# A change to a kernel

A Trainium2 kernel in raw Bass. Each change is traced through the code before it is run; then its result is given, and at the end why.

## The inputs

From the reference program:

~~~python
D_MODEL = 1024
BATCH = 1
SEQ = 1024
DEPTH = 1
GRID_W = 64
EPS = 1e-6
D_MIX = D_MODEL
NA_HEAD_DIM = 64
NA_WIDTH = D_MIX // 2
NA_HEADS = NA_WIDTH // NA_HEAD_DIM
NA_KH = 8
NA_KW = 16
DN_HEAD_DIM = 128
DN_WIDTH = D_MIX - NA_WIDTH
DN_HEADS = DN_WIDTH // DN_HEAD_DIM
DN_CONV = 5
DN_CHUNK = 64
IN_SIZES = (NA_WIDTH,) * 4 + (DN_WIDTH,) * 4 + (DN_HEADS,) * 4
D_IN = sum(IN_SIZES)
CHUNK = 64
Q_BLOCK = 128
SB_HEADS = 8
SB_HEAD_DIM = D_MODEL // SB_HEADS
SB_WIDTH = SB_HEADS * SB_HEAD_DIM
RET_HEADS = 4
RET_KEY_DIM = D_MODEL // RET_HEADS
RET_VAL_DIM = D_MODEL // RET_HEADS
RET_QK_WIDTH = RET_HEADS * RET_KEY_DIM
RET_WIDTH = RET_HEADS * RET_VAL_DIM
ROPE_BASE = 10000.0
SPLIT_SIZES = (SB_WIDTH, SB_WIDTH, SB_WIDTH, SB_WIDTH,
               RET_QK_WIDTH, RET_QK_WIDTH, RET_WIDTH, RET_WIDTH,
               D_MODEL, D_MODEL)
IN_COLS = sum(SPLIT_SIZES)
SPLIT_POINTS = tuple(int(v) for v in np.cumsum(SPLIT_SIZES)[:-1])
_drawn_inputs = setup_inputs
def setup_inputs(seed=0):
    out = dict(first_inputs(seed))
    for name, value in second_inputs(seed + 1).items():
        if name != "x":
            out[name + "_2"] = value
    return out
def setup_inputs(seed=0):
    import zlib
    import numpy as np
    out = dict(_drawn_inputs(seed))
    spreads = {}
    factors = {'norm_w': 3.753,
     'qk_gain_q': 8.0,
     'qk_gain_k': 8.0,
     'rpb': 41.444,
     'dn_norm_w': 16.819,
     'b_merge_2': 64.0,
     'sb_q_gain_2': 64.0,
     'sb_k_gain_2': 64.0,
     'ret_out_gain_2': 33.24,
     'norm_gain_2': 4.203}
    for name, (base, spread) in spreads.items():
        noise = np.random.default_rng([zlib.crc32(name.encode()), seed]).standard_normal(out[name].shape)
        drawn = base * np.exp(spread * noise) if base else spread * noise
        out[name] = __import__('jax').numpy.asarray(drawn.astype(out[name].dtype))
    for name, factor in factors.items():
        out[name] = (out[name] * factor).astype(out[name].dtype)
    return out
~~~

## The kernel

This version passes the check below. Parts that the changes do not touch are left out, as marked.

~~~python
import numpy as np
import concourse.bass as bass
from concourse import mybir
from concourse.alu_op_type import AluOpType as ALU
from contextlib import ExitStack
F32 = mybir.dt.float32
F32R = mybir.dt.float32r
ACT = mybir.ActivationFunctionType
AX = mybir.AxisListType
EPS = 1e-6
NEG = -1.0e30
class Queue:
    def __init__(self, sem, chained, clock, tail):
        self.sem, self.chained = sem, chained
# ... lines 15 to 20 left out
    def put(self, fn, after=(), sig=True, free=False, cost=100.0):
        waits = []
        start = max([self.t] + [self.clock.get((id(m), v), 0.0) for m, v in after])
        self.t = start + cost
        own = [(self.sem, self.own[0])] if self.chained and not free and self.own[0] else []
        for sem, v in [*after, *own]:
            if self.seen.get(id(sem), 0) < v:
                self.seen[id(sem)] = v
                waits.append((sem, v))
        self.items.append((waits, fn, sig))
        if sig:
            self.n += 1
            self.own[0] = self.n
            self.clock[(id(self.sem), self.n)] = self.t + self.tail
        if self.chained:
            self.clock["side"] = max(self.clock.get("side", 0.0), self.t + self.tail)
        return (self.sem, self.n)
    def last(self):
        return (self.sem, self.n)
    def play(self, eng):
        for waits, fn, sig in self.items:
            best = {}
            for sem, v in waits:
                if id(sem) not in best or best[id(sem)][1] < v:
                    best[id(sem)] = (sem, v)
            for sem, v in best.values():
                eng.wait_ge(sem, v)
            ins = fn(eng)
            if sig is True:
                ins.then_inc(self.sem, 1)
            elif sig:
                ins.then_inc(sig, 16)
class Slot:
    def __init__(self, sem):
        self.sem, self.n = sem, 0
    def token(self):
        return (self.sem, self.n)
def build(nc, x, norm_w, w_in, gq, gk, rpb, conv_w, a_log, dt_bias, dn_w, w_out,
# ... lines 59 to 61 left out
    with ctx:
        def sb(name, shape, dt=F32):
# ... lines 64 to 66 left out
        def scratch(name, shape):
            return nc.dram_tensor(name, shape, F32, kind="Internal").ap()
# ... lines 69 to 77 left out
        NRAW = 4
        RAW = sb("RAW", [128, NRAW, 512])
        TM = sb("TM", [128, 3, 4096])
        WKW = 11184
        WK = sb("WK", [128, WKW])
# ... lines 83 to 92 left out
        pool = Queue(semaphore("s_pool"), True, clock, 100.0)
# ... lines 94 to 97 left out
                n *= d
            return n
        slots = []
        def slot(name):
            s = Slot(semaphore(name))
# ... lines 103 to 109 stand in the diff
            p = i.shape[0]
            b = i.base_partition() if callable(i.base_partition) else i.base_partition
            idn = ident[b:b + p, b:b + p] if p < 128 else ident
            return pe.put(lambda e: e.transpose(o, i, idn), after, sig, cost=60)
        def af(o, i, func, after=(), par=False, **kw):
            return act.put(lambda e: e.activation(o, i, func, **kw), after, free=par, cost=70 + 0.83 * width(o))
        def tt(q, o, a, b, op, after=()):
            c = 150 + 160 * width(o) if op == ALU.pow else 70 + (1.04 if q is dve else 2.4) * width(o)
            return q.put(lambda e: e.tensor_tensor(o, a, b, op), after, cost=c)
# ... lines 119 to 123 left out
        def stt(o, a, s, b, op0, op1, after=()):
            return dve.put(lambda e: e.scalar_tensor_tensor(out=o, in0=a, scalar=s, in1=b, op0=op0, op1=op1), after,
                           cost=70 + 1.04 * width(o))
        def red(o, i, op, after=(), axis=AX.X):
            return dve.put(lambda e: e.tensor_reduce(o, i, axis, op), after, cost=70 + 1.04 * width(i))
        def recip(o, i, after=()):
            return dve.put(lambda e: e.reciprocal(o, i), after, cost=70 + 6.3 * width(o))
        def mset(q, o, v, after=()):
            return q.put(lambda e: e.memset(o, v), after)
        def dma(q, s, o, i, after=()):
            if q is sp:
                sp.put(lambda e: e.dma_start(o, i), after, s.sem)
                sp.n -= 1
            else:
                kept = q.own[0]
                q.put(lambda e: e.dma_start(o, i), after, s.sem)
                q.n -= 1
                q.own[0] = kept
            s.n += 16
            clock[(id(s.sem), s.n)] = q.t + 2000.0 + width(o) * 128 * 4 / 200.0
            return s.token()
# ... lines 145 to 157 left out
        nw2 = keep.take(8)
# ... lines 159 to 165 left out
        def x_load(t):
            dma(sp, c_x[t], TM[:, 1 + t // 4, (t % 4) * 1024:(t % 4 + 1) * 1024], x[t * 128:(t + 1) * 128, :])
# ... lines 168 to 181 left out
        def rsqrt(cols, n, after=()):
# ... lines 183 to 189 left out
        w2_segs = w_in2.rearrange("r (s c) -> r s c", c=1024)
        def add_block(width, src, gain=None):
            blocks.append((width, src, gain))
        na_order = ["na0", "na1", "gates", "dn0", "na2", "dn1", "dn2", "na3", "dn3", "dz"]
        for b in na_order:
            n = int(b[-1]) if b[-1].isdigit() else 0
            if b == "gates":
                add_block(16, lambda k: w_in[k * 128:(k + 1) * 128, 4096:4112], nw)
            elif b == "dz":
                add_block(512, lambda k: w_segs[k * 128:(k + 1) * 128, 7, :], nw)
            elif b[:2] == "na":
                add_block(512, lambda k, p=n: w_segs[k * 128:(k + 1) * 128, 0:4, p * 128:(p + 1) * 128], nw)
            else:
# ... lines 203 to 218 stand in the diff
        tiles = [(b, k) for b in range(len(blocks)) for k in range(8)]
        c_raw = [slot(f"c_raw{i}") for i in range(NRAW)]
        raw_free = [[] for _ in range(NRAW)]
        wh_free = [[] for _ in range(NSLOT)]
        ready = {}
        prepped = [0]
        loaded = [0]
        def load_next():
# ... lines 227 to 230 left out
            width, src, _ = blocks[b]
# ... lines 232 to 237 left out
        def prep_next():
# ... lines 239 to 242 left out
            width, _, gain = blocks[b]
            r, w = RAW[:, n % NRAW, 0:width], WH[:, n % NSLOT, :]
            arrived = (c_raw[n % NRAW].sem, 16 * (n // NRAW + 1))
# ... lines 246 to 257 left out
        for _ in range(NRAW):
# ... lines 259 to 286 left out
        def spawn(g):
            side.append(Stream(g))
        def pump(idle=False):
            ran = [s.step() for s in list(side)]
            if idle and not any(ran):
                later = [s.wake for s in side if s.wake > pe.t]
                assert later, "streams wait for each other"
                pe.t = min(later)
# ... lines 295 to 302 stand in the diff
        mb = [0]
        mfree = [[] for _ in range(8)]
        ring_banks = list(range(8))
        open_bank = [None]
        def next_bank():
# ... lines 308 to 311 left out
        def use_banks(banks, after=()):
# ... lines 313 to 316 left out
        def token_groups(consume, after_tile, width=512):
            b = cur[0]
            cur[0] += 1
            assert blocks[b][0] == width
            while prepped[0] < 8 * b + 8:
                prep_next()
            for t in range(8):
                tile_tokens = after_tile(t)
                open_bank[0] = m = next_bank()
                ps = bank(m, width)
                for k in range(8):
                    n = 8 * b + k
                    w = WH[:, n % NSLOT, :]
                    aft = [ready[n]]
                    if k == 0:
                        aft += mfree[m] + tile_tokens
                    hh, hl = HH[:, k, t * 128:(t + 1) * 128], HL[:, k, t * 128:(t + 1) * 128]
                    mm(ps, hh, w[:, 0:width], k == 0, False, after=aft)
                    mm(ps, hh, w[:, 512:512 + width], False, False)
                    tok = mm(ps, hl, w[:, 0:width], False, k == 7, sig=(k == 7 or t == 7))
                    if t == 7:
                        wh_free[n % NSLOT] = [tok]
                        prep_next() if prepped[0] < 8 * b + 16 and prepped[0] - NSLOT < 8 * b + k + 1 else None
                    pump()
                mfree[m] = consume(t, ps, tok)
                open_bank[0] = None
                if t < 7 and prepped[0] < 8 * b + 8 + NSLOT - 8:
                    prep_next()
        def channel_groups(consume, after_tile):
# ... lines 346 to 350 left out
            for c in range(3):
                for th in range(2):
                    open_bank[0] = m = next_bank()
                    ps = bank(m)
# ... lines 355 to 374 left out
        def to_stationary(t, src, after):
            dst = slice(t * 128, (t + 1) * 128)
            for half_ in range(2):
                m = next_bank()
                ps = bank(m)
# ... lines 380 to 390 left out
        def staged(t):
            while t not in ht:
                pump(True)
            return [ht[t]]
        act.put(lambda e: e.preload_act_table_set("natural_log_exp_and_others"), sig=False)
        ht = {}
        tm_free = [[] for _ in range(3)]
        use_banks(list(range(6)))
        def norm_in():
            for t in range(8):
                X = TM[:, 1 + t // 4, (t % 4) * 1024:(t % 4 + 1) * 1024]
                s = af(PS[:, 3072:4096], X, ACT.Square, after=[c_x[t].token()], accum_out=ss[:, 112 + t:113 + t])
                r = rsqrt((112 + t, 113 + t), 1024, after=[s])
                a = ts(dve, X, X, rs[:, 112 + t:113 + t], None, ALU.mult, after=[r])
                yield
                tm_free[1] = tm_free[2] = [to_stationary(t, X, [a])]
                yield "next"
        spawn(norm_in())
        for i_ in range(8):
# ... lines 410 to 417 stand in the diff
        area = Area(DNFIX, WKW - 512)
        tri = area.take(256).rearrange("p (d c) -> p d c", d=2)
        onesq = area.take(128)
        dnw = area.take(128)
        cw = area.take(60).rearrange("p (g j) -> p g j", j=5)
        cst = area.take(16)
# ... lines 424 to 436 stand in the diff
        kT = area.take(1024)
        S = [area.take(576) for _ in range(2)]
        PT = [area.take(640) for _ in range(2)]
        acc = area.take(2)
        nm = area.take(2)
# ... lines 442 to 444 left out
        stg = [area.take(512) for _ in range(3)]
        assert area.at <= DNFIX
        c_tab = [slot("c_tab0"), slot("c_tab1")]
        c_mix = [slot(f"c_mix{i}") for i in range(3)]
        w_start = []
        tab_free = [[], []]
        def load_table(h):
            T = tab[h % 2]
            tok = None
            for ro in range(2):
                src = rpb[h, 1 - ro:15 - ro, :, :].rearrange("j w c -> w j c")
                tok = dma(pool, c_tab[h % 2], T[ro * 64:(ro + 1) * 64, 0:14, :], src, after=tab_free[h % 2])
            F = T[:, 0:14, :]
            for ro in range(2):
                Fh = T[ro * 64:(ro + 1) * 64, 0:14, :]
                a = pool.put(lambda e, Fh=Fh: e.affine_select(
                    out=Fh[:, :, 0:48], in_=Fh[:, :, 0:48], pattern=[[0, 14], [1, 48]], compare_op=ALU.is_ge,
                    fill=NEG, base=8, channel_multiplier=-1), [tok])
                a = pool.put(lambda e, Fh=Fh: e.affine_select(
                    out=Fh[:, :, 16:64], in_=Fh[:, :, 16:64], pattern=[[0, 14], [-1, 48]], compare_op=ALU.is_ge,
                    fill=NEG, base=7 - 16, channel_multiplier=1))
            a = pool.put(lambda e: e.tensor_copy(T[:, 14:23, :], T[:, 2:11, :]))
            a = mset(pool, T[64:128, 14, :], NEG)
            a = mset(pool, T[0:64, 22, :], NEG)
            return a
        def transposed(dst, src, gain, after, bk, free):
            for g in range(2):
                for j in range(4):
                    tok = tr(bank(bk)[:, j * 128:(j + 1) * 128], src(g * 4 + j), after=[*after, *free], sig=(j == 3))
                if gain is None:
                    free = [af(dst[:, g * 512:(g + 1) * 512], bank(bk), ACT.Copy, after=[tok])]
                else:
                    free = [af(dst[:, g * 512:(g + 1) * 512], bank(bk), ACT.Copy, after=[tok, t_gain], scale=gain)]
                yield free
        def exp_ln_set():
            act.put(lambda e: e.preload_act_table_set("natural_log_exp_and_others"), sig=False, cost=1300)
        def silu_in_place(z, e, after=()):
            a = af(z, z, ACT.Silu, after=after)
            if e:
# ... lines 484 to 491 stand in the diff
            qk = B[:, :, 0:256].rearrange("p t (g d) -> p t g d", d=64)
            c0 = (p % 3) * 32
            r = rsqrt((c0, c0 + 32), 64, after=[ev])
            sc = rs[:, c0:c0 + 32].rearrange("p (t g) -> p t g", g=4)
            for t in range(8):
                a = tt(dve, qk[:, t], qk[:, t], sc[:, t].unsqueeze(2).to_broadcast([128, 4, 64]), ALU.mult, after=[r])
            yield
            while p and not (done.get(("na", p - 1, 0)) and done.get(("na", p - 1, 1))):
                yield "idle"
            free = [*state.get("pt_free0", []), *state["pe_na"][0], *state["pe_na"][1]]
            for dst, o, g in ((qT, 0, naq), (kT, 128, nak)):
                for f in transposed(dst, lambda t, o=o: B[:, t, o:o + 128], g, [a, *w_start], 4, free):
# ... lines 504 to 509 left out
        def na_head(p, buf, h):
            B = TM[:, buf, :].rearrange("p (t c) -> p t c", c=512)
# ... lines 512 to 516 left out
            T = tab[h]
# ... lines 518 to 523 left out
            for i in range(8):
# ... lines 525 to 534 left out
                b = dve.put(lambda e, Sb=Sb, nk=nk, tb=tb, c0=c0: e.tensor_tensor_reduce(
                    out=Sb[:, 0:nk], in0=PS[:, c0:c0 + nk], in1=tb, scale=-1.0, scalar=3.0e38, op0=ALU.add,
                    op1=ALU.min, accum_out=nm[:, h:h + 1]), [tok, tok_tab, *state.get(key("s"), []), *state.get(key("e"), [])],
                    cost=70 + 1.04 * nk)
# ... lines 539 to 577 left out
        def na_consume(buf, p):
            B = TM[:, buf, :].rearrange("p (t c) -> p t c", c=512)
            def f(t, ps, tok):
                a = af(B[:, t, :], ps, ACT.Copy, after=[tok, *tm_free[buf]])
                q = B[:, t, 0:256]
                tt(dve, sqt, q, q, ALU.mult, after=[a, *w_start])
                c0 = (p % 3) * 32 + t * 4
                red(ss[:, c0:c0 + 4], sqt.rearrange("p (g d) -> p g d", d=64), ALU.add)
                return [a]
            return f
# ... lines 588 to 599 left out
        def gates_side(tok):
# ... lines 601 to 624 left out
            ps = bank(m)
# ... lines 626 to 644 left out
        dn_st = {}
        def transposed_ring(dst, src, after):
            for g in range(2):
# ... lines 648 to 650 left out
                a = af(dst[:, g * 512:(g + 1) * 512], bank(m), ACT.Copy, after=[tok])
                mfree[m] = [a]
                yield a
        def load_raw(h, RB, after):
            R = RB.rearrange("p (g t) -> p g t", t=1028)
            mset(pool, R[:, :, 0:2], 0.0, after=after)
            pad = mset(pool, R[:, :, 1026:1028], 0.0)
            return [pad, dma(pool, c_r[h % 2], R[:, :, 2:1026], dnr_d[h], after=[*after, *spilled[("dn", h)]])]
        def dn_prepare(h, RB, raw, after):
# ... lines 660 to 665 stand in the diff
                for j in range(1, 5):
                    a = stt(C[:, c, :], R[:, c, j:j + 1024], w[:, j:j + 1], C[:, c, :], ALU.mult, ALU.add, after=[a])
                    yield
            s = silu_in_place(C, True, after=[a])
            yield
            qt = RB[:, 0:1024].rearrange("p (t c) -> p t c", c=128)
            kt0 = RB[:, 1024:2048].rearrange("p (t c) -> p t c", c=128)
            e = RB[:, 2048:3072].rearrange("p (t c) -> p t c", c=128)
            kt = TM[:, ob, 2048:3072].rearrange("p (t c) -> p t c", c=128)
            vt = TM[:, ob, 3072:4096].rearrange("p (t c) -> p t c", c=128)
            for c, dst in ((0, qt), (1, kt0), (2, vt)):
                for f in transposed_ring(dst.rearrange("p t c -> p (t c)"), lambda t, c=c: C[:, c, t * 128:(t + 1) * 128], [s]):
                    yield
            for n, src in ((0, qt), (1, kt0)):
                b = af(e, src, ACT.Square, after=[dve.last()])
                yield
                a = red(ss[:, 96 + n * 8:104 + n * 8], e, ALU.add, after=[b])
                yield
            a = rsqrt((96, 112), 1.0, after=[a])
            yield
            a = ts(dve, rs[:, 96:104], rs[:, 96:104], 128.0 ** -0.5, None, ALU.mult, after=[a])
            a = tt(dve, qt, qt, rs[:, 96:104].unsqueeze(2).to_broadcast([128, 8, 128]), ALU.mult)
            a = tt(dve, kt, kt0, rs[:, 104:112].unsqueeze(2).to_broadcast([128, 8, 128]), ALU.mult, after=[f])
            yield
            for c, src in ((0, qt), (1, kt)):
                for f in transposed_ring(C[:, c, :], lambda t, src=src: src[:, t, :], [a]):
                    yield
            dn_st[("in", h)] = [f, a]
            done[("prep", h)] = True
        def prepare_first():
            while not done.get(("naw", 1)) or not done.get(("naw", 2)):
                yield "idle"
            RB = TM[:, 2, 0:3084]
# ... lines 699 to 704 stand in the diff
                token_groups(gt_consume, lambda t: [], width=16)
                spawn(gates_side(act.last()))
            elif b == "dz":
                token_groups(lambda t, ps, tok: spill(ps, tok, dz_d[t * 128:(t + 1) * 128, :], "dz"), lambda t: [])
            elif b[:2] == "dn":
                channel_groups(lambda c, th, ps, tok, h=n: spill(ps, tok, dnr_d[h, :, c, th * 512:(th + 1) * 512], ("dn", h)), [])
                if n == 0:
                    spawn(prepare_first())
            else:
# ... lines 714 to 720 stand in the diff
                        w_start.extend(mfree[b_])
                spawn(na_side(n, buf, dve.last()))
                spawn(na_head(n, buf, 0))
# ... lines 724 to 730 stand in the diff
        St = area.take(256).rearrange("p (d c) -> p d c", d=2)
        Vn = area.take(256).rearrange("p (d c) -> p d c", d=2)
        lent.close()
        H0 = lent.enter_context(nc.sbuf_tensor("H0", [128, 8192], F32))
        H1 = lent.enter_context(nc.sbuf_tensor("H1", [128, 8192], F32))
        RBS = [H0[:, 0:3084], H0[:, 3084:6168]]
        mk32 = H0[:, 6168:6168 + 14 * 128].rearrange("p (m c) -> p m c", c=128)
        sets.append([H1[:, i * 512:(i + 1) * 512] for i in range(7)])
        MK = H1[:, 3584:3584 + 14 * 64].bitcast(mybir.dt.bfloat16).rearrange("p (l d c) -> p l d c", l=7, d=2)
        c_mk = slot("c_mk")
        mset(dve, St, 0.0, after=mark)
# ... lines 742 to 761 stand in the diff
            before = 4 * h + j - 3
            while not done.get(("prep", h)) or (before >= 0 and not done.get(("rec", before // 4, before % 4))):
                yield "idle"
            AT, X, XT, Y, aT, E, TB = sets[ss_]
            b0, b1 = ((3, 4), (5, 6), (0, 1))[ss_]
            A, Bk = bank(b0), bank(b1)
            u4 = lambda a: a.rearrange("p (u c) -> p u c", c=128)
            d4 = lambda a: a.rearrange("p (d s c) -> p d s c", d=2, s=2)
            chunks = [2 * j, 2 * j + 1, 6 - 2 * j, 7 - 2 * j]
            cols = [d * 32 + h * 8 + c for d, c in zip((0, 0, 1, 1), chunks)]
            kT_ = TM[:, ob, 1024:2048]
            qT_ = TM[:, ob, 0:1024]
# ... lines 774 to 782 left out
            gr = mm(A, onesq, TB, True, True, after=[b, *fr], sig=True)
# ... lines 784 to 789 left out
            qe = af(TB, A, ACT.Exp)
            tri4 = tri.unsqueeze(2).to_broadcast([128, 2, 2, 128])
            yield
            e = tt(pool, d4(E), d4(E), tri4, ALU.mult, after=[e])
            beta_row = af(X, Bk, ACT.Copy, after=[br])
            yield
            for u in range(4):
                kk = mm(u4(A)[:, u, :], cs(kT_, chunks[u]), cs(kT_, chunks[u]), True, True, after=[qe, e, *src],
                        sig=(u == 3))
            for u in range(4):
                kq = mm(u4(Bk)[:, u, :], cs(kT_, chunks[u]), cs(qT_, chunks[u]), True, True, after=[beta_row],
                        sig=(u == 3))
# ... lines 802 to 832 stand in the diff
                else:
                    a = tt(dve, XT, XT, Bk, ALU.add, after=[z])
                yield
            for u in range(4):
                vb = af(u4(Y)[:, u, :], cs(vt, chunks[u]), ACT.Copy, after=[z, *src], par=u > 0, scale=beta[:, cols[u]:cols[u] + 1])
                kb = af(u4(E)[:, u, :], cs(kt, chunks[u]), ACT.Copy, after=[a], par=True, scale=bg[:, cols[u]:cols[u] + 1])
            for d in range(2):
                c0 = chunks[2 * d]
                qg = tt(dve, AT[:, d * 256:(d + 1) * 256], TB[:, d * 256:(d + 1) * 256],
# ... lines 842 to 855 left out
        def recursion(h, ob):
# ... lines 857 to 863 left out
            for j in range(4):
                while not done.get(("pre", h, j)):
                    yield "idle"
                AT, X, XT, Y, aT, E, TB = sets[(4 * h + j) % 3]
                u4 = lambda a: a.rearrange("p (u c) -> p u c", c=128)
                pre = dn_st[("out", h, j)]
                for s in range(2):
# ... lines 871 to 894 left out
                    dn_st["free7"] = [a]
                    yield
                dn_st[("set", (4 * h + j) % 3)] = [pe.last(), a]
                done[("rec", h, j)] = True
            out_free[ob] = [pe.last(), a]
            done[("dn", h)] = True
            zt = TM[:, ob, 0:1024].rearrange("p (t c) -> p t c", c=128)
            e = TM[:, ob, 1024:2048].rearrange("p (t c) -> p t c", c=128)
            lz = dma(pool, c_dz, zt, dz_d.rearrange("(t p) c -> p t c", p=128)[:, :, h * 128:(h + 1) * 128],
                     after=[*spilled["dz"], pool.last(), *out_free[ob]])
            a = af(e, OA, ACT.Square, after=[pe.last(), pool.last(), a])
            a = red(ss[:, 48:56], e, ALU.add, after=[a])
# ... lines 907 to 912 stand in the diff
            a = tt(dve, OA, OA, dnw.unsqueeze(1).to_broadcast([128, 8, 128]), ALU.mult)
            a = tt(pool, OA, OA, zt, ALU.mult, after=[lz, a])
            out_free[ob] = [a]
            w = dma(pool, c_mix[2], mix_d.rearrange("(t p) c -> p t c", p=128)[:, :, 512 + h * 128:512 + (h + 1) * 128],
                    OA, after=[a])
            dn_st["oa_free"] = [w]
            done[("dnall", h)] = True
            yield
        def lane(s):
            for n in range(s, 16, 3):
                yield from half_inverse(n // 4, OB[n // 4], n % 4, s)
# ... lines 924 to 937 left out
        mark = fence()
        use_banks(list(range(8)), mark)
        ring = [area.take(1024) for _ in range(4)]
# ... lines 941 to 951 left out
        def stage_in(src_d):
            fed = {}
            for t in range(8):
# ... lines 955 to 957 left out
                buf, tok, i = fed[t]
# ... lines 959 to 975 left out
            def f(t, ps, tok):
                o = xt(t)[:, cb * 512:(cb + 1) * 512]
                a = tt(dve, o, ps, o, ALU.add, after=[tok, c_xr[t].token()])
                if cb:
                    todo.append((t, a, tok))
                return [a]
# ... lines 982 to 999 left out
        ht = ht2
        area = Area(base, WKW - 512)
        mark = fence()
# ... lines 1003 to 1008 left out
        mset(dve, sqt, 0.0, after=mark)
        mset(pool, tail, 0.0, after=mark)
        act.put(lambda e: e.activation(lanes[0]["L"][:, 0:1], sqt[:, 0:1], ACT.Copy), [*mark, dve.last()])
        dma(pool, c_sb, sm, masks[17], after=mark)
        w_start = [dve.last(), act.last(), pool.last(), c_sb.token()]
# ... lines 1014 to 1016 left out
        tm_free = [list(mark) for _ in range(3)]
        state = {}
        def norm_consume(buf, dh, ng, cols):
            B = TM[:, buf, :].rearrange("p (t c) -> p t c", c=512)
            def f(t, ps, tok):
                a = af(B[:, t, :], ps, ACT.Copy, after=[tok, *tm_free[buf]])
                q = B[:, t, 0:256]
                tt(dve, sqt, q, q, ALU.mult, after=[a, *w_start])
                red(ss[:, cols + t * ng:cols + t * ng + ng], sqt.rearrange("p (g d) -> p g d", d=dh), ALU.add)
                return [a]
            return f
        def sb_side(h, buf, ev):
# ... lines 1029 to 1033 left out
            B = TM[:, buf, :].rearrange("p (t c) -> p t c", c=512)
# ... lines 1035 to 1105 left out
        sgf = [[] for _ in range(3)]
# ... lines 1107 to 1109 left out
            def f(t, ps, tok):
                i = n_s[0] % len(sbufs)
                n_s[0] += 1
                s = sbufs[i]
                a = tt(dve, s, ps, brow, ALU.add, after=[tok, br, *w_start, *sgf[i]])
                br_free[0] = [a]
                w = dma(pool, c_sg[i], sig_d[g, t * 128:(t + 1) * 128, cb * 512:(cb + 1) * 512], s, after=[a])
                sgf[i] = [w]
                return [a]
            return f
        def merge_gate(g, cb):
            br = dma(pool, c_br, brow, b_merge[g:g + 1, cb * 512:(cb + 1) * 512].to_broadcast([128, 512]),
                     after=br_free[0])
            token_groups(m_consume(g, cb, br), lambda t: [])
        for h in sb_order:
            if not isinstance(h, int):
                merge_gate(*h)
                continue
            buf = h % 3
            while h >= 3 and not done.get(("sb", h - 3)):
# ... lines 1130 to 1135 stand in the diff
        CS = area.take(2048).rearrange("p (s t c) -> p s t c", s=2, c=128)
        RQ = area.take(2048).rearrange("p (d t) -> p d t", d=2)
        RK = area.take(2048).rearrange("p (d t) -> p d t", d=2)
        tq = [area.take(256).rearrange("p (g c) -> p g c", g=2) for _ in range(4)]
        Sr = [area.take(512).rearrange("p (d e) -> p d e", d=2) for _ in range(2)]
# ... lines 1141 to 1143 left out
        grow = area.take(256)
        sbufs = [area.take(512) for _ in range(2)]
        c_rt = slot("c_rt")
        c_gr = slot("c_gr")
        c_ob = slot("c_ob")
        mset(dve, aTr, 0.0, after=mark)
        mset(pool, tq[2], 0.0, after=mark)
        act.put(lambda e: e.activation(Sr[0][:, 0, 0:1], aTr[:, 0:1], ACT.Copy), [*mark, dve.last()])
        dma(pool, c_rt, CS, cossin.rearrange("s (t p) c -> p s t c", p=128), after=mark)
        dma(pool, c_rt, rm, retmask.rearrange("h p c -> p h c"), after=mark)
        dma(pool, c_rt, rc, retcol, after=mark)
        w_start = [dve.last(), act.last(), pool.last(), c_rt.token()]
# ... lines 1156 to 1170 stand in the diff
                c = CS[:, 0, t, :].unsqueeze(1).to_broadcast([128, 2, 128])
                s = CS[:, 1, t, :].unsqueeze(1).to_broadcast([128, 2, 128])
                tt(dve, tq[0], t1, c, ALU.mult, after=[*ev, *w_start])
                a = tt(dve, tq[1], t2, s, ALU.mult)
                b = tt(pool, tq[2], t1, s, ALU.mult, after=[*ev, *w_start])
                b = tt(pool, tq[3], t2, c, ALU.mult)
                tt(dve, t1, tq[0], tq[1], ALU.subtract, after=[b])
                b = tt(pool, t2, tq[2], tq[3], ALU.add, after=[a])
                yield
# ... lines 1180 to 1185 stand in the diff
                    for f in transposed(dst[:, dh, :], lambda t, o=o, dh=dh: BX[:, t, o + dh * 128:o + dh * 128 + 128],
                                        None, [*rope, *w_start, *state["qk"]], 4, free):
                        free = f
                        yield
            state["b4"] = free
            tr_done = [pe.last(), free[0]]
            while not done.get(("vz", h)):
                yield "idle"
            tr_done = [*tr_done, *done[("vz", h)]]
# ... lines 1195 to 1226 left out
            pe_done = pe.last()
# ... lines 1228 to 1230 left out
            a = red(ss[:, h % 2 * 8:h % 2 * 8 + 8], e, ALU.add)
            r = rsqrt((h % 2 * 8, h % 2 * 8 + 8), 256, after=[a])
            yield
            tt(dve, O, O, rs[:, h % 2 * 8:h % 2 * 8 + 8].unsqueeze(2).to_broadcast([128, 8, 256]), ALU.mult, after=[r])
            a = tt(dve, O, O, grow.unsqueeze(1).to_broadcast([128, 8, 256]), ALU.mult, after=[gr])
            state["grow"] = [a]
            a = tt(dve, O, O, BY[:, :, 256:512], ALU.mult, after=[sz])
            w = dma(pool, c_ob, ob_d.rearrange("(t p) c -> p t c", p=128)[:, :, h * 256:(h + 1) * 256], O, after=[a])
# ... lines 1239 to 1255 stand in the diff
        mark = fence()
        use_banks(list(range(8)), mark)
        ring = [area.take(1024) for _ in range(4)]
        sgt = [area.take(512) for _ in range(4)]
        ot = [area.take(512) for _ in range(4)]
        c_st = [slot(f"c_st{i}") for i in range(4)]
        c_ot = [slot(f"c_ot{i}") for i in range(4)]
        ring_free = [list(mark) for _ in range(4)]
        nring[0] = 0
        c_ring[:] = [slot(f"c_ringb{i}") for i in range(4)]
        sg_free = [list(mark) for _ in range(4)]
# ... lines 1267 to 1288 left out
        def swap_in(src_d, left, new):
            ahead = {}
            for t in range(8):
# ... lines 1292 to 1296 left out
                buf, tok, i = ahead[t]
# ... lines 1298 to 1308 left out
            def f(t, ps, tok):
                s, st, i = fed.pop(t)
                m = merged(t)[:, cb * 512:(cb + 1) * 512]
                st = af(s, s, ACT.Sigmoid, after=[st])
                if g == 0:
                    a = b = tt(dve, m, ps, s, ALU.mult, after=[tok, st, *mark])
                else:
                    a = tt(dve, s, ps, s, ALU.mult, after=[tok, st])
                    b = tt(dve, m, m, s, ALU.add)
                sg_free[i] = [b]
                mdone[t] = b
                return [a]
# ... lines 1321 to 1329 left out
        ht = new
# ... lines 1331 to 1335 left out
        ht = new
        def final_consume(cb):
            def f(t, ps, tok):
                s, st, i = fed.pop(t)
                o = ot[n_o[0] % 4]
                j = n_o[0] % 4
                n_o[0] += 1
                a = tt(dve, o, ps, s, ALU.add, after=[tok, st, *ot_free[j]])
                sg_free[i] = [a]
                w = dma(pool, c_ot[j], out[t * 128:(t + 1) * 128, cb * 512:(cb + 1) * 512], o, after=[a])
                ot_free[j] = [w]
                return [a]
# ... lines 1348 to 1354 left out
        def _(eng):
            sp.play(eng)
            for sem, v in ends:
                eng.wait_ge(sem, v)
        @block.tensor
        def _(eng):
            pe.play(eng)
        @block.scalar
        def _(eng):
            act.play(eng)
        @block.vector
        def _(eng):
            dve.play(eng)
        @block.gpsimd
        def _(eng):
            pool.play(eng)
def constants():
    i = np.arange(128)
    eye = np.eye(128, dtype=np.float32)
    planes = [eye]
# ... lines 1375 to 1381 stand in the diff
    planes += [(i[:, None] <= i[None, :]).astype(np.float32), (i[:, None] >= i[None, :]).astype(np.float32)]
    planes += [(i[:, None] > i[None, :]).astype(np.float32)]
    masks = np.stack(planes)
    inv = (10000.0 ** (-np.arange(0, 256, 2, dtype=np.float32) / np.float32(256))).astype(np.float32)
    ang = np.arange(1024, dtype=np.float32)[:, None] * inv[None, :]
    cs = np.stack([np.cos(ang), np.sin(ang)]).astype(np.float32)
    rm = np.zeros((4, 128, 128), np.float32)
    rc = np.zeros((128, 8), np.float32)
    for h in range(4):
        lg = np.log1p(-np.exp2(-5.0 - h))
# ... lines 1392 to 1396 left out
def kernel(**inputs):
# ... lines 1398 to 1400 left out
    masks, cs, rm, rc = constants()
# ... lines 1402 to 1428 left out
    for name, v in arrays.items():
        v = np.ascontiguousarray(v)
        given[f"in_{name}"] = v
        args.append(nc.dram_tensor(f"in_{name}", v.shape, mybir.dt.from_np(v.dtype), kind="ExternalInput").ap())
    args.append(nc.dram_tensor("out_0", [1024, 1024], F32, kind="ExternalOutput").ap())
# ... lines 1434 to 1436 left out
~~~

## The check

Each version is built for the chip and then run in the instruction-level simulator with its race detector on. The run must end, and the outputs must be finite and agree with the reference within bounds. A version can fail by a data race, a semaphore race, a deadlock, NaN or inf, wrong values, a read of memory that it has not written, or a refusal by the build. The simulator fills memory that was never written with NaN and refuses most reads of bytes that still belong to an earlier tile.

## Change 1, to the kernel above

~~~diff
--- before.py
+++ after.py
@@ -103,7 +103,7 @@
             slots.append(s)
             return s
         def mm(o, l, r, start, stop, after=(), sig=False):
-            passes = 4 if l.dtype == F32 else 1
+            passes = 2.1 if l.dtype == F32 else 1
             return pe.put(lambda e: e.matmul(o, l, r, start=start, stop=stop), after, sig,
                           cost=passes * max(64, width(r)) / 2.4)
         def tr(o, i, after=(), sig=False):
@@ -203,16 +203,18 @@
                 add_block(384, lambda k, h=n: w_segs[k * 128:(k + 1) * 128, 4:7, h * 128:(h + 1) * 128], nw)
         for cb in range(2):
             add_block(512, lambda k, cb=cb: w_out[k * 128:(k + 1) * 128, cb * 512:(cb + 1) * 512])
-        sb_order = [0, 1, 2, 3, 4, (0, 0), 5, (0, 1), 6, 7, (1, 0)]
+        sb_order = [0, 1, 2, (0, 0), 3, 4, (0, 1), 5, 6, 7]
         for h in sb_order:
             if isinstance(h, int):
                 add_block(512, lambda k, h=h: w2_segs[k * 128:(k + 1) * 128, 0:4, h * 128:(h + 1) * 128], nw2)
             else:
                 add_block(512, lambda k, g=h: w2_segs[k * 128:(k + 1) * 128, 8 + g[0], g[1] * 512:(g[1] + 1) * 512], nw2)
-        for h in range(4):
-            for s in (4, 6):
-                add_block(512, lambda k, h=h, s=s: w2_segs[k * 128:(k + 1) * 128, s:s + 2, h * 256:(h + 1) * 256], nw2)
-        add_block(512, lambda k: w2_segs[k * 128:(k + 1) * 128, 9, 512:1024], nw2)
+        ret_order = [(0, 4), (0, 6), (1, 4), "m0", (1, 6), (2, 4), (2, 6), (3, 4), (3, 6), "m1"]
+        for b in ret_order:
+            if isinstance(b, str):
+                add_block(512, lambda k, c=512 * int(b[1]): w2_segs[k * 128:(k + 1) * 128, 9, c:c + 512], nw2)
+            else:
+                add_block(512, lambda k, h=b[0], s=b[1]: w2_segs[k * 128:(k + 1) * 128, s:s + 2, h * 256:(h + 1) * 256], nw2)
         for w in (w_sb, w_ret, w_out2):
             for cb in range(2):
                 add_block(512, lambda k, w=w, cb=cb: w[k * 128:(k + 1) * 128, cb * 512:(cb + 1) * 512])
@@ -295,8 +297,9 @@
         def drain():
             while side:
                 pump(True)
-        def fence():
-            marks = [q.last() for q in (pe, act, dve, pool)] + [s.token() for s in slots if s.n and s not in c_raw]
+        def fence(but=()):
+            marks = [q.last() for q in (pe, act, dve, pool)] + [
+                s.token() for s in slots if s.n and s not in c_raw and s not in but]
             marks = [m for m in marks if m[1]]
             return marks
         cur = [0]
@@ -410,8 +413,9 @@
             pe.t += 1000.0
             pump()
             prep_next()
-            if i_ < 6:
-                x_load(2 + i_)
+            if i_ >= 3:
+                x_load(i_ - 1)
+        x_load(7)
         ts(dve, naq, naq, 0.125, None, ALU.mult, after=[t_const2])
         t_gain = ts(dve, sq_, sq_, 128.0 ** -0.5, None, ALU.mult)
         DNFIX = WKW - 512 - 1036
@@ -424,13 +428,8 @@
         G, g_, beta, kdf, eGL, bg = (area.take(64) for _ in range(6))
         gtmp = area.take(64)
         c_dn = slot("c_dn")
-        dma(pool, c_dn, tri, masks[15:17].rearrange("m p c -> p m c"))
-        dma(pool, c_dn, dnw, dn_w.to_broadcast([128, 128]))
-        dma(pool, c_dn, cw, conv_w)
-        dma(pool, c_dn, cst[:, 0:8], a_log.to_broadcast([128, 8]))
-        dma(pool, c_dn, cst[:, 8:16], dt_bias.to_broadcast([128, 8]))
         mset(dve, onesq, 1.0)
-        t_dn = c_dn.token()
+        t_dn = (c_dn.sem, 5 * 16)
         area = Area(base, WKW - 512)
         tab = [area.take(23 * 64).rearrange("p (j c) -> p j c", c=64) for _ in range(2)]
         qT = area.take(1024)
@@ -484,8 +483,6 @@
                 exp_ln_set()
             return a
         state = {"pe_na": [[], []], "table": {}}
-        state["table"][0] = load_table(0)
-        state["table"][1] = load_table(1)
         done = {}
         def na_side(p, buf, ev):
             B = TM[:, buf, :].rearrange("p (t c) -> p t c", c=512)
@@ -660,6 +657,7 @@
             ob = OB[h]
             R = RB.rearrange("p (g t) -> p g t", t=1028)
             C = TM[:, ob, 0:3072].rearrange("p (g t) -> p g t", t=1024)
+            yield raw[1]
             for c in range(3):
                 w = cw[:, c * 4 + h, :]
                 a = af(C[:, c, :], R[:, c, 0:1024], ACT.Copy, after=[*raw, t_dn, *after], scale=w[:, 0:1])
@@ -699,6 +697,17 @@
             raw = load_raw(0, RB, tm_free[2])
             yield
             yield from dn_prepare(0, RB, raw, tm_free[1])
+        def first_tile_hook(t):
+            tok = staged(t)
+            if 7 in ht and not state["table"]:
+                state["table"][0] = load_table(0)
+                state["table"][1] = load_table(1)
+                dma(pool, c_dn, tri, masks[15:17].rearrange("m p c -> p m c"))
+                dma(pool, c_dn, dnw, dn_w.to_broadcast([128, 128]))
+                dma(pool, c_dn, cw, conv_w)
+                dma(pool, c_dn, cst[:, 0:8], a_log.to_broadcast([128, 8]))
+                dma(pool, c_dn, cst[:, 8:16], dt_bias.to_broadcast([128, 8]))
+            return tok
         for b in na_order:
             n = int(b[-1]) if b[-1].isdigit() else 0
             if b == "gates":
@@ -714,7 +723,7 @@
                 buf = n % 3
                 while n == 3 and not done.get(("naw", 0)):
                     pump(True)
-                token_groups(na_consume(buf, n), staged)
+                token_groups(na_consume(buf, n), staged if n else first_tile_hook)
                 if n == 0:
                     use_banks([0, 1])
                     for b_ in range(2, 8):
@@ -724,7 +733,8 @@
                 spawn(na_head(n, buf, 1))
         drain()
         area = Area(base, DNFIX)
-        mark = fence()
+        late_mark = fence()
+        mark = fence(c_mix)
         use_banks([2], mark)
         OA = area.take(1024).rearrange("p (t c) -> p t c", c=128)
         sets = [[area.take(512) for _ in range(7)] for _ in range(2)]
@@ -742,20 +752,23 @@
         act.put(lambda e: e.activation(OA[:, 0, 0:1], St[:, 0, 0:1], ACT.Copy), [*mark, dve.last()])
         dma(pool, c_mk, mk32, masks[1:15].rearrange("m p c -> p m c"), after=mark)
         dn_mark = [dve.last(), act.last()]
-        dn_st["raw"] = [None, None]
-        dn_st["raw"][1] = load_raw(1, RBS[1], mark)
+        dn_st["raw"] = [None, load_raw(1, RBS[1], mark)]
         dn_st["raw"][0] = load_raw(2, RBS[0], mark)
-        dn_mark.append(pool.last())
-        mkt = dve.put(lambda e: e.tensor_copy(MK.rearrange("p l d c -> p (l d) c"), mk32), [c_mk.token(), *dn_mark])
+        mkt = []
+        def masks_in():
+            yield c_mk.token()
+            mkt.append(act.put(lambda e: e.activation(MK.rearrange("p l d c -> p (l d) c"), mk32, ACT.Copy),
+                               [c_mk.token()], cost=1560))
+        spawn(masks_in())
         dn_st["free7"] = []
         c_dz = slot("c_dz")
-        out_free = {1: list(mark)}
+        out_free = {1: late_mark}
         def prepare_lane():
             for h in range(1, 4):
                 raw = dn_st["raw"][h % 2]
                 while h == 3 and not done.get(("dnall", 0)):
                     yield "idle"
-                yield from dn_prepare(h, RBS[h % 2], raw, out_free[1] if h == 3 else dn_mark)
+                yield from dn_prepare(h, RBS[h % 2], raw, out_free[1] if h == 3 else late_mark)
                 if h + 2 < 4:
                     dn_st["raw"][h % 2] = load_raw(h + 2, RBS[h % 2], [pe.last(), act.last(), dve.last()])
         def half_inverse(h, ob, j, ss_):
@@ -802,31 +815,37 @@
             yield
             a = tt(dve, aT, Bk, E, ALU.mult, after=[kq, e])
             tt(dve, AT, A, E, ALU.mult, after=[kk])
-            stt(AT, AT, -1.0, X, ALU.mult, ALU.mult, after=[beta_row])
-            yield
+            at = stt(AT, AT, -1.0, X, ALU.mult, ALU.mult, after=[beta_row])
+            yield
+            while not mkt:
+                yield "idle"
             mk = lambda l: MK[:, l].unsqueeze(2).to_broadcast([128, 2, 2, 128])
-            tt(pool, d4(XT), d4(AT), MK[:, 6].unsqueeze(2).to_broadcast([128, 2, 2, 128]), ALU.mult, after=[mkt, dve.last()])
+            tt(pool, d4(XT), d4(AT), MK[:, 6].unsqueeze(2).to_broadcast([128, 2, 2, 128]), ALU.mult, after=[*mkt, at])
             a = tt(pool, u4(XT), u4(XT), ident.unsqueeze(1).to_broadcast([128, 4, 128]), ALU.add)
+            am = tt(pool, d4(E), d4(AT), mk(0), ALU.mult)
             yield
             for u in range(4):
                 t_ = tr(u4(A)[:, u, :], u4(XT)[:, u, :], after=[a], sig=(u == 3))
             a = xe = af(X, A, ACT.Copy, after=[t_])
             yield
+            lx = []
             for l in range(6):
                 for u in range(4):
-                    y = mm(u4(A)[:, u, :], u4(AT)[:, u, :], u4(X)[:, u, :], True, True, after=[a, xe] if u == 0 else (), sig=(u == 3))
+                    y = mm(u4(A)[:, u, :], u4(E)[:, u, :], u4(X)[:, u, :], True, True, after=[a, xe, am] if u == 0 else (), sig=(u == 3))
+                if l < 5:
+                    am = tt(pool, d4(E), d4(AT), mk(l + 1), ALU.mult, after=[y])
                 if l:
                     o_, i_, z_ = late_xt
-                    tt(dve, o_, o_, i_, ALU.add, after=[z_])
-                yield
-                ym = tt(dve, d4(Y), d4(A), mk(l), ALU.mult, after=[y])
+                    lx = [tt(dve, o_, o_, i_, ALU.add, after=[z_])]
+                yield
+                ym = af(Y, A, ACT.Copy, after=[y])
                 yield
                 if l < 5:
                     for u in range(4):
-                        z = mm(u4(A)[:, u, :], u4(XT)[:, u, :], u4(Y)[:, u, :], True, True, after=[ym], sig=(u == 3))
+                        z = mm(u4(A)[:, u, :], u4(XT)[:, u, :], u4(Y)[:, u, :], True, True, after=[ym, *lx], sig=(u == 3))
                     xa = tt(dve, X, X, A, ALU.add, after=[z])
                 for u in range(4):
-                    z = mm(u4(Bk)[:, u, :], u4(Y)[:, u, :], u4(XT)[:, u, :], True, True, after=[ym], sig=(u == 3))
+                    z = mm(u4(Bk)[:, u, :], u4(Y)[:, u, :], u4(XT)[:, u, :], True, True, after=[ym, *lx], sig=(u == 3))
                 if l < 5:
                     a = xa
                     late_xt = (XT, Bk, z)
@@ -907,6 +926,7 @@
             r = rsqrt((48, 56), 128, after=[a])
             out_free[ob] = [dve.last()]
             yield
+            yield lz
             lz = silu_in_place(zt, True, after=[lz])
             yield
             tt(dve, OA, OA, rs[:, 48:56].unsqueeze(2).to_broadcast([128, 8, 128]), ALU.mult, after=[r])
@@ -1130,6 +1150,19 @@
                 pump(True)
             token_groups(norm_consume(buf, 128, 2, (h % 3) * 16), lambda t: [ht[t]])
             spawn(sb_side(h, buf, dve.last()))
+        def plain_consume(buf):
+            B = TM[:, buf, :].rearrange("p (t c) -> p t c", c=512)
+            def f(t, ps, tok):
+                return [af(B[:, t, :], ps, ACT.Copy, after=[tok, *tm_free[buf]])]
+            return f
+        while not done.get(("sb", 5)):
+            pump(True)
+        token_groups(plain_consume(2), lambda t: [])
+        first_q = act.last()
+        while not done.get(("sb", 6)):
+            pump(True)
+        token_groups(plain_consume(0), lambda t: [])
+        first_v = act.last()
         drain()
         area = Area(base, WKW - 512)
         mark = fence()
@@ -1156,15 +1189,9 @@
         tm_free = [list(mark) for _ in range(3)]
         state = {"b4": [], "b5": [], "b6": [], "qk": []}
         gam = [1.0 - 2.0 ** (-5.0 - h) for h in range(4)]
-        def plain_consume(buf):
-            B = TM[:, buf, :].rearrange("p (t c) -> p t c", c=512)
-            def f(t, ps, tok):
-                return [af(B[:, t, :], ps, ACT.Copy, after=[tok, *tm_free[buf]])]
-            return f
         def ret_side(h, bx, by, ev):
             BX = TM[:, bx, :].rearrange("p (t c) -> p t c", c=512)
             BY = TM[:, by, :].rearrange("p (t c) -> p t c", c=512)
-            gr = dma(pool, c_gr, grow, ret_gain[h:h + 1, :].to_broadcast([128, 256]), after=[*w_start, *state.get("grow", [])])
             for t in range(8):
                 v = BX[:, t, :].rearrange("p (g s c) -> p g s c", g=2, s=2)
                 t1, t2 = v[:, :, 0, :], v[:, :, 1, :]
@@ -1180,6 +1207,7 @@
             rope = [b, dve.last()]
             while h and not done.get(("ret", h - 1)):
                 yield "idle"
+            gr = dma(pool, c_gr, grow, ret_gain[h:h + 1, :].to_broadcast([128, 256]), after=[*w_start, *state.get("grow", [])])
             free = state["b4"]
             for dst, o in ((RQ, 0), (RK, 256)):
                 for dh in range(2):
@@ -1239,17 +1267,21 @@
             tm_free[bx] = [w, pe_done, a]
             tm_free[by] = [pe_done, a]
             done[("ret", h)] = True
-        for h in range(4):
-            bx, by = 2 * h % 3, (2 * h + 1) % 3
+        sgf = [list(mark) for _ in range(2)]
+        spawn(ret_side(0, 2, 0, [first_q]))
+        done[("vz", 0)] = [first_v]
+        for h in range(1, 4):
+            bx, by = (2 * h + 2) % 3, 2 * h % 3
             while h >= 2 and not done.get(("ret", h - 2)):
                 pump(True)
             token_groups(plain_consume(bx), lambda t: [])
             spawn(ret_side(h, bx, by, [act.last()]))
-            while h and not done.get(("ret", h - 1)):
+            if h == 1:
+                merge_gate(1, 0)
+            while not done.get(("ret", h - 1)):
                 pump(True)
             token_groups(plain_consume(by), lambda t: [])
             done[("vz", h)] = [act.last()]
-        sgf = [list(mark) for _ in range(2)]
         merge_gate(1, 1)
         drain()
         area = Area(base)
@@ -1375,7 +1407,7 @@
     for b in (2, 4, 8, 16, 32, 64):
         pair = (i[:, None] // (2 * b)) == (i[None, :] // (2 * b))
         low = pair & (i[:, None] // b % 2 == 1) & (i[None, :] // b % 2 == 0)
-        planes += [low.astype(np.float32), low.T.astype(np.float32)]
+        planes += [low.T.astype(np.float32), low.astype(np.float32)]
     pair = (i[:, None] // 2) == (i[None, :] // 2)
     low = pair & (i[:, None] % 2 == 1) & (i[None, :] % 2 == 0)
     planes += [low.T.astype(np.float32), low.astype(np.float32)]
~~~

### Trace

1. The diff in order:
   - `mm` cost 4 to 2.1: planning clock only.
   - `sb_order` and `ret_order`: weight block list.
   - `fence(but)`: may omit slots.
   - `x_load` is issued later.
   - The `c_dn` DMAs and `load_table` move into `first_tile_hook`; `t_dn` becomes `(c_dn.sem, 80)`.
   - `dn_prepare` and `recursion` yield DMA tokens.
   - `mark = fence(c_mix)`, with `late_mark` for the TM users.
   - `MK` is filled by ScalarE in `masks_in`.
   - `half_inverse` masks `AT` into `E`, evacuates with ScalarE, and adds `lx`.
   - The first two retention blocks run before the drain, TM slots are renumbered, the `grow` load moves, `sgf` is set earlier.
   - Mask planes 1..12 swap within each pair.

2. Do the blocks match their consumers? The sb phase takes 0,1,2,(0,0),3,4,(0,1),5,6,7. Then `plain_consume(2)` takes (0,4) and `plain_consume(0)` takes (0,6). At h=1 come (1,4), `merge_gate(1, 0)` on "m0", (1,6); h=2 takes (2,4),(2,6); h=3 takes (3,4),(3,6); `merge_gate(1, 1)` takes "m1". All ten agree and all are 512 wide.

3. Are all x tiles loaded, and before their reader? The old loop loads 2..7 at i_=0..5. The new one loads 2,3,4,5,6 at i_=3..7, then 7. A token taken before its load would be `(sem, 0)` and give no wait. `norm_in` has two yields per tile, so at one resume per pump, tile 0 uses pumps 0 and 1, tile 1 pumps 2 and 3, tile 2 starts at pump 4, after `x_load(2)` at i_=3; tile 3 starts at pump 6, after its load at i_=4. The handling of "next" in `Stream` is left out. The planned arrival of a tile is 2000 + 1024*128*4/200, about 4600 ns, against 1000 ns per pump, and `put` records that delay for wakes, which can only push the reader later. The printed lines show no early read.

4. Is `t_dn` reachable? The hook runs at each tile of na0. `staged(7)` cannot return before 7 is in `ht`, so at t=7 at the latest both tables and five DMAs are issued: 5*16 = 80. `state["table"]` guards against a second issue. Gates, table users and `dn_prepare` are created after na0. A wait for the full 80 covers all five, and the Trainium skill's DMA page makes only the full increment mean landed data. The constants' destinations lie above `DNFIX`, the tables below it; neither aliases the other.

5. Can omitting `c_mix` from `mark` expose a buffer? New layout relative to base: `OA` 0..1024, sets 1024..8192, `St` 8192..8448, `Vn` 8448..8704. Old layout: tables 2944, qT 3968, kT 4992, S 6144, PT 7424, acc and nm 7428, then left-out takes, then `stg` of 1536. `St` therefore overlaps `stg`. If the `c_mix` stores read `stg`, `mset(dve, St, 0.0, after=mark)` races. The source of those stores is in lines left out. `spill` is also left out, and is the evident client of a 512-wide staging buffer. What is printed is that the users moved to `late_mark` are exactly the writers of `TM[:, ob]` (`dn_prepare` and `out_free[1]`), while WK, H0 and H1 users keep `mark`. That fits attention output stored from TM. No printed line shows a `c_mix` store reading WK here, so the suspicion stays open but unproved.

6. Do TM writes in `dn_prepare` still wait? The first write to `C` has `after=[*raw, t_dn, *after]` with `late_mark`; later writes follow that ScalarE token. Head 0 was prepared under `tm_free[1]`. The later `OA` store on `c_mix[2]` follows na2's store, whose slot 2 was already handed over by `tm_free[2]` to `load_raw(0, ...)` on the pool queue.

7. Is new memory first touched after `mark` on every engine? dve by the `St` memset, act by the `OA` activation, pool by the mk32 DMA's waits. Dropping `pool.last()` from `dn_mark` removes only the order with the RBS pads, and `raw` carries the pad token to their reader. `MK` is written by act after `c_mk.token()`, and act has passed `mark`. H1 sets end at 3584, where MK begins.

8. Can `while not mkt` hang the planner? `masks_in` is spawned first and needs only the DMA token; `pump(True)` advances the clock to a wake. The token handling of `Stream` is left out; its `wake` field exists in the passing code. No cycle of semaphore waits appears.

9. Is the inverse the same algebra? Before: Y = (A X) masked by low. Now `E` = AT masked by low.T, so E.T X = (A masked by low) X. X is block diagonal at size b, so right multiplication stays within column blocks and both forms agree. The planes became low.T, low for d=0,1, the needed transpose. Plane 13 and 14, used as `MK[:, 6]` directly on `AT`, are unchanged, and masks 15..17 too.

10. Hazards on `E` and Y. `am` at level 0 follows the pool wait on `at`, which follows both dve reads of `E`. At l=0..4 `am` for l+1 waits `y`, the last reader, and the next `y` waits `am`. `ym` on act writes Y after `y(l)`, which follows z(l-1) on PE; the Trainium skill's TensorE page states that matmuls complete in program order. At l=5 no mask 6 is formed. `kb` overwrites `E` after `a`, which follows the last z and so y(5). Pool touches only SBUF here.

11. Hazards on XT and the banks. The dve `ym` used to order the late XT addition ahead of z. Now `lx` does: l=0 `[]`, with XT from pool already awaited by the transpose; l=1 waits the addition of level 0; l=5 that of level 4. The same token frees bank Bk. Bank A passes y, act `ym`, z, dve `xa`, next y waiting `a=xa`. Each transfer has a token.

12. Retention TM slots: h=0 uses 2,0; h=1 1,2; h=2 0,1; h=3 2,0. The early Q write waits done sb 5 (slot 2), the early V write sb 6 (slot 0); head 7 owns slot 1. At h=1, slot 2 waits ret 0; at h=2, slot 0 has ret 0 and slot 1 waits ret 1; at h=3, slot 2 waits ret 1 and slot 0 ret 2. `tm_free` is looked up at call time, so the shared closure sees the right list.

13. `sgf` has two entries before `merge_gate(1, 0)`, matching two `sbufs`. The `grow` load after ret h-1 reads the fresh `state["grow"]`, ordering it after the last reader. `vz` for head 0 is `[first_v]`.

14. The riskiest new accesses are the `St` and set writes after `fence(c_mix)`; the split into `mark` and `late_mark`, with TM writers on the latter, closes them as far as printed lines reach. The inner loop is closed by `lx`, `am` and `y`. The forecast is a pass, with residual risk in the hidden `c_mix` source.

Verdict before the run: it passes the check (chance of passing: 77 in 100).

### Result

The version passed the check.

## Why change 1 passed

A near version failed with a data race:

~~~text
RaceCondition: Single-core race (core 0)
WRITE(WK) without proper synchronization with prior op WRITE(WK) that updates c_gr to 16, but this WRITE only waited on c_gr >= 0. Both are SDMA packets (numbered per (queue, engine) ring, over the whole run, in the order their producers registered them): prior is packets on SWDGE queue 0 (qPoolDynamic) engines 0,1,2,3,4,5,6,7,8,9,10,11,12,13,14,15 (#123 on engine 0); current is packets on SWDGE queue 0 (qPoolDynamic) engines 0,1,2,3,4,5,6,7,8,9,10,11,12,13,14,15 (#125 on engine 0): same ring (engine 0), but no packet from #123 up to (not including) #125 carries DMB or WB, and a bit on the lat [cut]
[cut]
~~~

From that version to this one:

~~~diff
--- before.py
+++ after.py
@@ -1193,5 +1193,4 @@
             BX = TM[:, bx, :].rearrange("p (t c) -> p t c", c=512)
             BY = TM[:, by, :].rearrange("p (t c) -> p t c", c=512)
-            gr = dma(pool, c_gr, grow, ret_gain[h:h + 1, :].to_broadcast([128, 256]), after=[*w_start, *state.get("grow", [])])
             for t in range(8):
                 v = BX[:, t, :].rearrange("p (g s c) -> p g s c", g=2, s=2)
@@ -1209,4 +1208,5 @@
             while h and not done.get(("ret", h - 1)):
                 yield "idle"
+            gr = dma(pool, c_gr, grow, ret_gain[h:h + 1, :].to_broadcast([128, 256]), after=[*w_start, *state.get("grow", [])])
             free = state["b4"]
             for dst, o in ((RQ, 0), (RK, 256)):
@@ -1408,5 +1408,5 @@
         pair = (i[:, None] // (2 * b)) == (i[None, :] // (2 * b))
         low = pair & (i[:, None] // b % 2 == 1) & (i[None, :] // b % 2 == 0)
-        planes += [low.astype(np.float32), low.T.astype(np.float32)]
+        planes += [low.T.astype(np.float32), low.astype(np.float32)]
     pair = (i[:, None] // 2) == (i[None, :] // 2)
     low = pair & (i[:, None] % 2 == 1) & (i[None, :] % 2 == 0)
~~~

The easiest place to break was the single `grow` row, which every retention head reloads. `ret_side(0, ...)` now starts from blocks computed before the drain. Only one token group, `token_groups(plain_consume(bx), ...)`, lies between its spawn and that of `ret_side(1, ...)`.

In the near version the `gr` load stood at the top of `ret_side`. Head 1 could evaluate `state.get("grow", [])` before head 0 had set `state["grow"] = [a]`, and so record no wait for head 0. The message shows this: a `WRITE(WK)` that updates `c_gr` to 16, then one that waited only on `c_gr >= 0`. The pair is likely the loads of heads 0 and 1.

This version issues the load after `while h and not done.get(("ret", h - 1))`. By then `state["grow"]` holds the multiply that waited on `gr` and read `grow`, so the next load follows both. The deciding rule is in the Trainium skill's DMA page and in the message: one queue does not order a DMA's write after an earlier DMA's write.

The kernel before the change had the load at the top too. There, two token groups separated the two spawns, which likely let head 0 set the list first.

On a chip. No chip run of this version is shown, and a pass in the simulator leaves that open.

The trace in hindsight. The forecast was right. Step 13 decided the point that the near version broke: "reads the fresh `state["grow"]`, ordering it after the last reader". It gave this one sentence, and did not note that the old position would read an empty list; step 14 ranked another access as riskiest.

Step 5's overlap recounts correctly: the assert against 9636 puts the start of `stg` at 8100 or lower, and its end is at least 8964, so it meets `St` at 8192 to 8448. Its view that the `c_mix` stores read TM was a guess. Step 3 on resumes, step 6 on the na2 store and step 8 on `Stream` also rested on left-out lines. The pass settles these doubts for the simulator only.

To carry over. When generators that share a buffer are made to start closer together, check that each reload reads its list of earlier users after the previous generator has filled it, because a list read while still empty records no wait and one DMA queue does not order the two writes.
